# A change to a kernel

A Trainium2 kernel in Tile. Each change is traced through the code before it is run; then its result is given, and at the end why.

## The inputs

From the reference program:

~~~python
D_MODEL = 1024
BATCH = 1
SEQ = 256
DEPTH = 1
HEAD_DIM = 128
MOBA_HEADS = 6
MOBA_BLOCK = 256
MOBA_TOPK = 3
MOBA_QCHUNK = 32
GMLP_GROUPS = 6
GMLP_GROUP_DIM = 128
GMLP_CHUNK = 128
XATTN_HEADS = 4
MEM_LEN = 256
ROPE_THETA = 500000.0
ROT_DIM = HEAD_DIM // 4
EPS = 1e-6
A_WIDTH = MOBA_HEADS * HEAD_DIM
B_WIDTH = GMLP_GROUPS * GMLP_GROUP_DIM
C_WIDTH = XATTN_HEADS * HEAD_DIM
IN_SPLITS = (A_WIDTH, A_WIDTH, A_WIDTH, A_WIDTH, B_WIDTH, B_WIDTH, B_WIDTH, C_WIDTH, C_WIDTH, D_MODEL, D_MODEL, D_MODEL)
IN_WIDTH = 4 * A_WIDTH + 3 * B_WIDTH + 2 * C_WIDTH + 3 * D_MODEL
kernel_name = "hybrid_moba_gmlp_xattn_gated_layer"
_drawn_inputs = setup_inputs
def setup_inputs(seed: int = 0) -> dict:
    key = jax.random.key(seed)
    ks = jax.random.split(key, 16)
    f32 = jnp.float32
    def nrm(k, shape, fan_in):
        return jax.random.normal(k, shape, f32) * (fan_in ** -0.5)
    def gain(k, shape):
        return 1.0 + 0.1 * jax.random.normal(k, shape, f32)
    return {
        "x": jax.random.normal(ks[0], (BATCH, SEQ, D_MODEL), f32),
        "mem": jax.random.normal(ks[1], (BATCH, MEM_LEN, D_MODEL), f32),
        "norm_g": gain(ks[2], (DEPTH, D_MODEL)),
        "mem_norm_g": gain(ks[3], (DEPTH, D_MODEL)),
        "final_norm_g": gain(ks[4], (D_MODEL,)),
        "w_in": nrm(ks[5], (DEPTH, D_MODEL, IN_WIDTH), D_MODEL),
        "w_mem_kv": nrm(ks[6], (DEPTH, D_MODEL, 2 * C_WIDTH), D_MODEL),
        "gmlp_ln_g": gain(ks[7], (DEPTH, B_WIDTH)),
        "w_spatial": nrm(ks[8], (DEPTH, GMLP_GROUPS, GMLP_CHUNK, GMLP_CHUNK), GMLP_CHUNK),
        "b_spatial": gain(ks[9], (DEPTH, GMLP_GROUPS, GMLP_CHUNK)),
        "w_branch_a": nrm(ks[10], (DEPTH, A_WIDTH, D_MODEL), A_WIDTH),
        "w_branch_b": nrm(ks[11], (DEPTH, B_WIDTH, D_MODEL), B_WIDTH),
        "w_branch_c": nrm(ks[12], (DEPTH, C_WIDTH, D_MODEL), C_WIDTH),
        "w_out": nrm(ks[13], (DEPTH, D_MODEL, D_MODEL), D_MODEL),
    }
def setup_inputs(seed=0):
    import zlib
    import numpy as np
    out = dict(_drawn_inputs(seed))
    spreads = {}
    factors = {'mem_norm_g': 8.0, 'gmlp_ln_g': 2.676, 'b_spatial': 4.25}
    for name, (base, spread) in spreads.items():
        noise = np.random.default_rng([zlib.crc32(name.encode()), seed]).standard_normal(out[name].shape)
        drawn = base * np.exp(spread * noise) if base else spread * noise
        out[name] = __import__('jax').numpy.asarray(drawn.astype(out[name].dtype))
    for name, factor in factors.items():
        out[name] = (out[name] * factor).astype(out[name].dtype)
    return out
~~~

## The kernel

This version passes the check below. Parts that the changes do not touch are left out, as marked.

~~~python
from contextlib import ExitStack
import numpy as np
import concourse.bass as bass
import concourse.tile as tile
from concourse import mybir
from concourse._compat import with_exitstack
from concourse.masks import make_identity
F32 = mybir.dt.float32
F32R = mybir.dt.float32r
BF16 = mybir.dt.bfloat16
AF = mybir.ActivationFunctionType
OP = mybir.AluOpType
AX = mybir.AxisListType
PSUM = bass.MemoryType.PSUM
D = 1024
S = 256
KD = D // 128
HA, GB, HC = 6, 6, 4
# ... lines 19 to 22 left out
CH = 1024
PIECE = 2 * CH
NG = 2 * KD
class Clock:
# ... lines 27 to 29 left out
        self.at, self.last, self.table = 0.0, None, AF.Sqrt
    def begin(self, ready=0.0):
        self.at, self.last = ready, None
    def step(self, eng, cost):
        hop = 0.0 if self.last in (None, eng) else 0.35 if self.last == "pe" else 0.08
        self.at = self.t[eng] = max(self.t[eng], self.at + hop) + cost
        self.last = eng
# ... lines 37 to 61 left out
        self.real, self.eng, self.clock = real, eng, clock
# ... lines 63 to 71 left out
class Units:
    def __init__(self, clock, ahead):
        self.clock, self.ahead = clock, ahead
        self.todo, self.done, self.end = [], {}, {}
    def add(self, name, fn, after=(), cost=(0, 0, 0, 0), gap=0, before=(), first=False, urgent=False):
        engines = [e for e, x in zip(("pe", "dve", "act", "pool"), cost) if x] or ["none"]
        unit = (name, fn, tuple(after), engines, gap, tuple(before), urgent)
        self.todo.insert(0 if first else len(self.todo), unit)
    def mark(self, name, i, end=None):
        self.done[name] = i
        self.end[name] = self.clock.at if end is None else end
    def slot(self, i, pe):
        k, now = self.clock, self.clock.t["pe"]
        rest = []
        todo, self.todo = self.todo, []
        for u in todo:
            name, fn, after, engines, gap, before, urgent = u
            ok = pe == (engines[0] == "pe") and all(a in self.done and self.done[a] + gap <= i for a in after) \
                and all(a in self.done for a in before)
            if ok:
                ready = max([self.end[a] for a in after] + [0.0])
                e = engines[0]
                if e == "pe":
                    ok = ready + 1.5 <= k.t["pe"]
                elif e != "none":
                    ok = ready <= max(k.t[e], now) + 0.05
                ok = ok and (urgent or all(k.t[e] - now <= self.ahead[e] for e in engines if e in self.ahead))
            if ok:
                k.begin(ready)
                fn()
                self.mark(name, i)
            else:
                rest.append(u)
        self.todo += rest
    def force(self, i, *names):
        for name in names:
            if name in self.done:
                continue
            u = next(u for u in self.todo if u[0] == name)
            self.force(i, *u[2], *u[5])
            if name in self.done:
                continue
            self.todo.remove(u)
            self.clock.begin(max([self.end[a] for a in u[2]] + [0.0]))
            u[1]()
            self.mark(name, i)
            print("FORCED", i, name)
@with_exitstack
def tile_hybrid_layer(ctx: ExitStack, tc: tile.TileContext, xw, memT, mem, x, fin_g, ln_g, w, w_sp, b_sp, rope, out):
    nc = tc.nc
    clock = Clock()
    pe, act_, dve, pool = (Timed(e, n, clock) for e, n in
                           ((nc.tensor, "pe"), (nc.scalar, "act"), (nc.vector, "dve"), (nc.gpsimd, "pool")))
    ctx.enter_context(tc.manual_schedule())
    const = ctx.enter_context(tc.tile_pool(name="const", bufs=1))
    act = ctx.enter_context(tc.tile_pool(name="act", bufs=1))
    wts = ctx.enter_context(tc.tile_pool(name="wts", bufs=1))
    work = ctx.enter_context(tc.tile_pool(name="work", bufs=2))
    psum = ctx.enter_context(tc.tile_pool(name="psum", bufs=1, space=PSUM))
    V = {}
# ... lines 132 to 141 stand in the diff
        return slice(h * 128, (h + 1) * 128)
    RAW, SPL, LEAD = 3, 4, 3
    raw, hi, lo = {}, {}, {}
    def raw_alloc(j):
        raw[j] = wts.tile([128, PIECE], F32, name="raw", tag="raw", bufs=RAW)
    def load_part(j, a, b):
        src = bass.AP(tensor=w.tensor, offset=w.offset + j * 128 * PIECE + a, ap=[[PIECE, 128], [1, b - a]])
        nc.sync.dma_start(raw[j][:, a:b], src)
    free = {}
    def load(j):
        free["d", j] = max(clock.t["pe"], free.get(("w", 2 * (j - RAW) + 1), 0.0)) + 5.0
        raw_alloc(j)
        load_part(j, 0, PIECE)
# ... lines 155 to 171 stand in the diff
            clock.begin(free["h", c])
            split_lo(c)
            free["w", c] = clock.at + 0.08
    def split2(src, dh, dl):
        act_.activation(dh, src, AF.Copy)
        dve.tensor_tensor(dl, src, dh.bitcast(F32), OP.subtract)
    XW = S + 512
    st = [act.tile([128, NG + 4 * XW], F32, name="st0", tag="p1"), act.tile([128, 4 * XW], F32, name="st1", tag="p2")]
    gain = st[0][:, 0:NG]
    gains = const.tile([128, NG], F32, name="gains")
    def st_k(k, a, b):
        o = (NG if k < 4 else 0) + (k % 4) * XW
        return st[k // 4][:, o + a:o + b]
    def load_st(queue, k, a, b):
        o = 0 if k < 4 else -NG - 4 * XW
        row, at = (NG + XW, 0) if k == 0 else (XW, 128 * (NG + k * XW))
        a, b = (a and a + NG, b + NG) if k == 0 else (a, b)
        src = bass.AP(tensor=xw.tensor, offset=xw.offset + at + a, ap=[[row, 128], [1, b - a]])
        o += NG + k * XW if k else 0
        queue.dma_start(st[k // 4][:, o + a:o + b], src)
# ... lines 192 to 204 left out
    V["xk"] = act.tile([128, 2, D], F32, name="xk", tag="xr")
# ... lines 206 to 218 left out
    hh = act.tile([128, KD, S], F32R, name="hh", tag="hh")
    hl = act.tile([128, KD, S], F32R, name="hl", tag="hl")
    def sq_tile():
        return work.tile([128, S], F32, name="sq", tag="sq", bufs=2)
# ... lines 223 to 226 left out
    bc = {}
    def row_squares(src, acc, junk):
        act_.activation(junk, src, AF.Square, accum_out=acc)
    def rms_rows(acc, dst):
        rt = work.tile([128, 2], F32, name="rt", tag="rt")
        act_.activation(rt, acc, AF.Sqrt, bias=eps, scale=1.0 / D)
# ... lines 233 to 238 left out
    def rms_bcast(name):
# ... lines 240 to 242 left out
        bc[name] = work.tile([128, S], F32, name="bc", tag="ssq", bufs=2)
        act_.activation(bc[name], p[:, 0:S], AF.Copy, scale=SCALE if name == "m" else 1.0)
    def gain_hi(src, g, dh):
        act_.activation(dh, src, AF.Copy, scale=g)
    def gain_lo(src, g, dh, dl):
        dve.scalar_tensor_tensor(dl, src, g, dh.bitcast(F32), op0=OP.mult, op1=OP.subtract)
    for c in range(4):
        split_alloc(c)
    for k in range(KD):
        c, a, g = k // 2, (k % 2) * 512, gain[:, k:k + 1]
        clock.begin(3.6 + 1.2 * k)
        if k < 2:
            dve.tensor_scalar(hh[:, k, :], x_k(k), g, None, op0=OP.mult)
        for o, e in (((0, 256), (256, 512)) if k == 0 else ((0, 512),)):
            act_.activation(hi[c][:, a + o:a + e], st_k(k, S + o, S + e), AF.Copy)
        if k >= 2:
            gain_hi(x_k(k), g, hh[:, k, :])
        gain_lo(x_k(k), g, hh[:, k, :], hl[:, k, :])
        dve.tensor_tensor(lo[c][:, a:a + 512], st_k(k, S, XW), hi[c][:, a:a + 512].bitcast(F32), OP.subtract)
    dve.tensor_copy(gains, gain)
    chunks = []
    for g in range(3):
        chunks += [("tok", "vvb", g * 512, 2 * i) for i in range(4)]
    light = [("fea", "ub", g) for g in range(GB)] + [("fea", "ga", g) for g in range(HA)]
    for h in range(HA):
        chunks += [("fea", "q", h), ("fea", "k", h)] + light[2 * h:2 * h + 2]
    chunks += [("fea", "qc", h) for h in range(HC)]
    chunks += [("fea", "mk", h) for h in range(HC)]
# ... lines 271 to 287 stand in the diff
    def mm3(p, s_hi, s_lo, m_hi, m_lo, first, last):
        pe.matmul(p, s_hi, m_hi, start=first, stop=False)
        pe.matmul(p, s_hi, m_lo, start=False, stop=False)
        pe.matmul(p, s_lo, m_hi, start=False, stop=last)
    def scaled_lo(dl, p, f, dh):
        dve.scalar_tensor_tensor(dl, p, f, dh.bitcast(F32), op0=OP.mult, op1=OP.subtract)
    def sub_lo(dl, p, dh):
        dve.tensor_tensor(dl, p, dh.bitcast(F32), OP.subtract)
    def later(name, fn, *args, cost=(0, 0.5, 0, 0), after=()):
        after = list(after) or [f"c{now[0]}"]
        U.add(name, lambda: fn(*args), cost=cost, after=after, first=True)
    def mm_tok(c):
        _, name, o, k0 = chunks[c]
# ... lines 301 to 307 stand in the diff
                parts = (((hh, hi, 0, 256), (hh, hi, 256, 512)) if k == 0 else ((hh, hi, 0, 512),)) \
                    + ((hl, hi, 0, 512), (hh, lo, 0, 512))
                for n, (src, wt, a, b) in enumerate(parts):
                    for t in range(2):
                        pe.matmul(acc[name, o][t][:, a:b], src[:, k, tsl(t)],
                                         wt[c][:, i * 512 + a:i * 512 + b], start=k + n == 0,
                                         stop=k == KD - 1 and n == len(parts) - 1)
                continue
            for t in range(2):
                mm3(acc[name, o][t], sh[:, k, tsl(t)], sl[:, k, tsl(t)], hi[c][:, i * 512:(i + 1) * 512],
                    lo[c][:, i * 512:(i + 1) * 512], k == 0, k == KD - 1)
        if k0 + 2 == KD and name == "vvb":
            U.add(f"ev{o}", lambda: evict_v(o), after=["xrms", f"c{c}"] + ([f"ev{o - 512}"] if o else []),
                  cost=(0, 0, 1.2, 0), first=True)
        elif k0 + 2 == KD and name == "sig":
            for t in range(2):
# ... lines 324 to 329 stand in the diff
                p, f = acc[name, o][t], rstm[:, t:t + 1]
# ... lines 331 to 336 stand in the diff
            slot_tile("v0", [128, 2, AW], "v0", F32R)
            slot_tile("v1", [128, AW], "v1")
            slot_tile("vb", [128, 2, BW], "vb")
        for t in range(2):
            p, f = acc["vvb", o][t], rstd[:, t:t + 1]
            n = max(0, min(512, AW - o))
            if n and t == 0:
                h, l = V["v0"][:, 0, o:o + n], V["v0"][:, 1, o:o + n]
                act_.activation(h, p[:, 0:n], AF.Copy, scale=f)
                later(f"v0l{o}", scaled_lo, l, p[:, 0:n], f, h)
            elif n:
# ... lines 348 to 353 stand in the diff
        dve.tensor_tensor(t, big, dh.bitcast(F32), OP.subtract)
        dve.tensor_tensor(dl, t, small, OP.add)
    def halves(name, dst, big, small):
        act_.activation(dst, small, AF.Copy)
        U.mark(name + "'", now[0])
# ... lines 359 to 365 stand in the diff
                mm3(p, hi[c][:, hsl(k)], lo[c][:, hsl(k)], V["mh"][:, k, :], V["ml"][:, k, :], k == 0, k == KD - 1)
        else:
            for k in range(KD):
                pe.matmul(p, hi[c][:, hsl(k)], V["nx"][:, k].rearrange("p a s -> p (a s)"), start=k == 0, stop=False)
                pe.matmul(p[:, S:2 * S], lo[c][:, hsl(k)], V["nh"][:, k, :], start=False, stop=k == KD - 1)
            big, small = p[:, 0:S], p[:, S:2 * S]
        if name in ("q", "k"):
            if name == "q" and h == 0:
                slot_tile("qk", [128, HA, 2, S], "p1")
            U.mark(f"{name}{h}'", now[0])
            U.add(f"{name}{h}", lambda: dve.tensor_reduce(V["qk"][:, h, int(name == "k"), :], p.rearrange(
                "p (a s) -> p s a", a=2), axis=AX.X, op=OP.add), after=[f"{name}{h}'"], cost=(0, 0.7, 0, 0), first=True)
        elif name in ("qc", "mk"):
            if name == "qc" and h == 0:
                slot_tile("cx", [128, 3, HC, S], "p2", F32R)
                slot_tile("qcl", [128, HC, S], "och", F32R)
            if name == "mk" and h == 0:
                slot_tile("mkl", [128, HC, S], "ocl", F32R)
            if name == "qc":
                act_.activation(V["cx"][:, 0, h, :], big, AF.Copy)
# ... lines 386 to 396 left out
        elif name in ("ga", "gc"):
            if h == 0:
                slot_tile(name, [128, HA if name == "ga" else HC, S], name)
# ... lines 400 to 416 left out
        return bass.AP(tensor=a.tensor, offset=a.offset, ap=[[0, 128], [1, n]])
# ... lines 418 to 432 left out
            row_squares(V["xk"][:, t, :], ssx[:, t:t + 1], act.tile([128, D], F32, name="jx", tag=("och", "ocl")[t]))
# ... lines 434 to 440 left out
    for k in range(KD):
        U.add(f"nxh{k}", urgent=True, fn=lambda k=k: gain_hi(x_k(k), gain[:, k:k + 1], V["nh"][:, k, :]), cost=(0, 0, 0.4, 0),
              after=[f"nm{k}", "nxa"])
        U.add(f"nxl{k}", urgent=True, fn=lambda k=k: gain_lo(x_k(k), gain[:, k:k + 1], V["nh"][:, k, :],
                                               V["nl"][:, k, :]), cost=(0, 0.4, 0, 0),
              after=[f"nxh{k}"])
    U.add("consts", setup_consts, after=["xrms"])
    def load_mem():
        for i in range(2):
            slot_tile(f"mt{i}", [128, KD // 2, S], f"mr{i}")
            nc.sync.dma_start(V[f"mt{i}"], memT[:, 4 * i:4 * i + 4, :])
        for t, g in enumerate(("och", "ocl")):
            slot_tile(f"mm{t}", [128, D], g)
            nc.sync.dma_start(V[f"mm{t}"], mem[:, t, :])
    def mem_alloc():
        slot_tile("mh", [128, KD, S], "hh", F32R)
        slot_tile("ml", [128, KD, S], "hl", F32R)
    def mem_k(k):
        return V[f"mt{k // 4}"][:, k % 4, :]
    U.add("load_mem", load_mem, after=["consts"])
    for t in range(2):
        U.add(f"msq{t}", lambda t=t: row_squares(V[f"mm{t}"], ssm[:, t:t + 1], V[f"mm{t}"]), after=["load_mem"],
              gap=6 + t, cost=(0, 0, 1.1, 0))
    U.add("mrow", lambda: (rms_rows(ssm, rstm), rms_diag(rstm, "m")), after=["msq0", "msq1"],
          cost=(0, 0.6, 0.3, 0))
# ... lines 466 to 475 stand in the diff
        i = 2 * (h % 2) + a
        pool.tensor_copy(ST["r", h // 2][32 * i:32 * i + 32, :], V["qk"][0:32, h, a, :])
    def turn(g):
        q = ST["r", g]
        sh = work.tile([128, S], F32, name="rs", tag="rs", bufs=1)
        dve.stream_shuffle(sh, q, [(i + 16) % 32 for i in range(32)])
        dve.tensor_tensor(sh, sh, trig[:, 1], OP.mult)
        dve.tensor_tensor(q, q, trig[:, 0], OP.mult)
        dve.tensor_tensor(q, q, sh, OP.add)
    def turn_back(h):
        for a in range(2):
            i = 2 * (h % 2) + a
            pool.tensor_copy(V["qk"][0:32, h, a, :], ST["r", h // 2][32 * i:32 * i + 32, :])
    def transpose4(p, blocks):
        for j, src in enumerate(blocks):
            pe.transpose(p[:, hsl(j)], src, ident)
    def softmax_exp(kind, h):
        nm, sign, srcs = ST[kind + "m", h]
        sm = work.tile([128, 2], F32, name="sm", tag="sm", bufs=4)
        p = work.tile([128, 512], F32, name="p", tag="p", bufs=3)
        off = [0, srcs[0].shape[-1], srcs[0].shape[-1] + srcs[1].shape[-1]]
        for t in range(2):
            act_.activation(p[:, off[t]:off[t + 1]], srcs[t], AF.Exp, bias=nm[:, t:t + 1], scale=sign,
                                 accum_out=sm[:, t:t + 1])
        ST[kind, h] = p, sm, off
    def softmax_norm(kind, h):
        p, sm, off = ST[kind, h]
        rc = work.tile([128, 2], F32, name="rc", tag="rc", bufs=3)
        dve.reciprocal(rc, sm)
        for t in range(2):
            pt = p[:, off[t]:off[t + 1]]
# ... lines 507 to 513 stand in the diff
        qk, qh, ql = ST["q", h]
        sub_lo(ql, qk, qh)
    def a_scores(h):
        q = V["qk"][:, h]
        _, qh, ql = ST["q", h]
# ... lines 519 to 532 stand in the diff
        ps, pth, ptl = ST[kind + "T", h]
        sub_lo(ptl[:, 0:n], ps[:, 0:n], pth[:, 0:n])
    def a_pT(h):
        p = ST["a", h][0]
        ps = bank()
        transpose4(ps, [p[:, hsl(j)] for j in range(3)])
        pth = p_tiles("a", h, ps)
        act_.activation(pth[:, 0:S], ps[:, 0:S], AF.Copy)
        ST["a1", h] = work.tile([128, 128], F32, name="pt1", tag="pt1", bufs=2)
        act_.activation(ST["a1", h], ps[:, S:S + 128], AF.Copy)
    def a_pv(h):
        _, pth, ptl = ST["aT", h]
        v0 = V["v0"]
        ps = bank()
        mm3(ps[:, 0:S], v0[:, 0, hsl(h)], v0[:, 1, hsl(h)], pth[:, 0:S], ptl[:, 0:S], True, False)
        pe.matmul(ps[:, 128:256], V["v1"][:, hsl(h)], ST["a1", h], start=False, stop=True)
        act_.activation(V["qk"][:, h, 0, :], ps[:, 0:S], AF.Copy)
    def back(stage, n):
        n -= 3 if stage == "p" else 2
        return [] if n < 0 else [f"a{stage}{n}" if n < HA else f"c{stage}{n - HA}"]
# ... lines 553 to 568 left out
    for g in range(HA // 2):
        for h in (2 * g, 2 * g + 1):
            for a, n in enumerate("qk"):
                U.add(f"ti{n}{h}", lambda h=h, a=a: turn_in(h, a), after=[f"{n}{h}"], cost=(0, 0, 0, 0.9),
                      before=[f"rope{2 * g - 1}"] if g else [])
# ... lines 574 to 586 left out
    for h in range(HA):
        if h == 2:
            mem_units()
        U.add(f"qsh{h}", lambda h=h: a_split_hi(h), after=[f"rope{h}"], cost=(0, 0, 0.45, 0),
              before=[f"as{h - 2}"] if h > 1 else [])
        U.add(f"qsl{h}", lambda h=h: a_split_lo(h), after=[f"qsh{h}"], cost=(0, 0.5, 0, 0))
        U.add(f"as{h}", lambda h=h: a_scores(h), after=[f"qsl{h}"], cost=(0.55, 0.75, 0, 0),
              before=[f"ae{h - 2}"] if h > 1 else [])
        U.add(f"ae{h}", lambda h=h: softmax_exp("a", h), after=[f"as{h}"], cost=(0, 0, 1.0, 0),
              before=["sqrts"] + back("p", h))
# ... lines 597 to 614 left out
    def c_pv(h):
        _, pth, ptl = ST["cT", h]
# ... lines 617 to 624 left out
    for h in range(HC):
        U.add(f"cs{h}", lambda h=h: c_scores(h), after=[f"qcl{h}", f"mkl{h}"], cost=(0.66, 0.7, 0, 0),
              before=[f"ce{h - 2}"] if h > 1 else [])
        U.add(f"ce{h}", lambda h=h: softmax_exp("c", h), after=[f"cs{h}"], cost=(0, 0, 1.1, 0),
              before=["sqrts"] + back("p", HA + h))
# ... lines 630 to 662 left out
    def two_split(name, views, after):
        def hi_part():
            src, dh, _ = views()
            act_.activation(dh, src, AF.Copy)
        def lo_part():
            src, dh, dl = views()
            dve.tensor_tensor(dl, src, dh.bitcast(F32), OP.subtract)
        U.add(name + "h", hi_part, after=after, cost=(0, 0, 0.5, 0))
        U.add(name, lo_part, after=[name + "h"], cost=(0, 0.6, 0, 0))
# ... lines 672 to 677 left out
    for i in range(3):
        hs = slice(2 * i, 2 * i + 2)
        U.add(f"ga_{i}", lambda hs=hs: gate_unit(V["qk"][:, hs, 0, :], V["ga"][:, hs, :]),
              after=[f"av{2 * i}", f"av{2 * i + 1}", "sga"], cost=(0, 0, 0, 1.2))
        two_split(f"oaT{i}", lambda hs=hs: (V["qk"][:, hs, 0, :], V["ah"][:, hs, :], V["al"][:, hs, :]),
                  [f"ga_{i}", "oaTa"])
    U.add("ocTa", alloc(("och", [128, HC, S], "och", F32R), ("ocl", [128, HC, S], "ocl", F32R)),
          after=[f"cs{h}" for h in range(HC)])
    for i in range(2):
        hs = slice(2 * i, 2 * i + 2)
        U.add(f"gc_{i}", lambda hs=hs: gate_unit(V["oc"][:, hs, :], V["gc"][:, hs, :]),
              after=[f"cv{2 * i}", f"cv{2 * i + 1}", "sgc"], cost=(0, 0, 0, 1.2))
        two_split(f"ocT{i}", lambda hs=hs: (V["oc"][:, hs, :], V["och"][:, hs, :], V["ocl"][:, hs, :]),
                  [f"gc_{i}", "ocTa"])
    for i in range(3):
        U.add(f"mix{i}", lambda i=i: mix_unit(i), after=["lna0", "lna1"], cost=(0.87, 0.7, 0, 0),
              before=[f"cp{HC - 1}"], gap=2)
    for i in range(3):
        U.add(f"mg{i}", lambda i=i: pool.tensor_tensor(
            V["ub"][:, 2 * i:2 * i + 2, :].rearrange("p g s -> p (g s)"),
            V["ub"][:, 2 * i:2 * i + 2, :].rearrange("p g s -> p (g s)"),
            ST["mix", i].rearrange("p g t s -> p (g t s)"), OP.mult), after=[f"mix{i}", f"gu{i}"],
            cost=(0, 0, 0, 1.2))
    U.add("obTa", alloc(("obh", [128, GB, S], "vb", F32R), ("obl", [128, GB, S], "v0", F32R)), after=["mix0", "mix1", "mix2"])
    for i in range(3):
# ... lines 703 to 728 stand in the diff
        if k == n - 1:
# ... lines 730 to 740 stand in the diff
    def mm_out(c, t, a=0, b=512):
# ... lines 742 to 748 stand in the diff
                hi[c][:, i * 512 + a:i * 512 + b], lo[c][:, i * 512 + a:i * 512 + b], k == 0, k == KD - 1)
    def out_part(col, t, a, b, i):
        z = V["xk"][:, t, col * 512 + a:col * 512 + b]
        dve.tensor_tensor(z, acc[col, t, a][:, a:b], z, OP.add)
        jk = work.tile([128, 512], F32, name="jk", tag="p", bufs=3)
        if (col, t, b) == (1, 1, 512):
            dve.tensor_tensor_reduce(jk[:, 0:b - a], z, z, 1.0, 0.0, OP.mult, OP.add, ss[:, t, i:i + 1])
        else:
            act_.activation(jk[:, 0:b - a], z, AF.Square, accum_out=ss[:, t, i:i + 1])
    def out_gain(t, a, b):
        z = V["xk"][:, t, a:b]
        pool.tensor_tensor(z, z, V["fing"][:, a:b], OP.mult)
    def out_bias(t, n):
        s = ss[:, t, 0:1]
        if n == 3:
            dve.tensor_tensor(fb[:, 2:3], s, ss[:, t, 1:2], OP.add)
            s = fb[:, 2:3]
        dve.tensor_scalar(fb[:, t:t + 1], s, 1.0 / D, EPS, op0=OP.mult, op1=OP.add)
    def out_store(t, n):
        rt = work.tile([128, 1], F32, name="rt1", tag="rt1")
        act_.activation(rt, ss[:, t, n - 1:n], AF.Sqrt, bias=fb[:, t:t + 1], scale=1.0 / D)
        rf = work.tile([128, 1], F32, name="rf", tag="rf")
        dve.reciprocal(rf, rt)
        z = V["xk"][:, t, :]
        act_.activation(z[:, 0:448], z[:, 0:448], AF.Copy, scale=rf)
        dve.tensor_scalar(z[:, 448:768], z[:, 448:768], rf, None, op0=OP.mult)
        dve.scalar_tensor_tensor(z[:, 768:D], z[:, 768:D], rf, V["fing"][:, 768:D], op0=OP.mult, op1=OP.mult)
# ... lines 776 to 818 stand in the diff
        out_part(col, 0, 0, 512, col)
        if col == 0:
            out_gain(0, 0, 512)
            out_bias(0, 2)
    out_gain(0, 512, 768)
    for i in range(2):
        mm_out(c0 + i, 1)
    out_store(0, 2)
    out_part(0, 1, 0, 512, 0)
    out_gain(1, 0, 512)
    for n in range(2):
        for i in range(2):
            mm_out(c0 + 2 + i, 1, n * 256, n * 256 + 256)
# ... lines 832 to 836 left out
def kernel(x, mem, norm_g, mem_norm_g, final_norm_g, w_in, w_mem_kv, gmlp_ln_g, w_spatial, b_spatial,
           w_branch_a, w_branch_b, w_branch_c, w_out):
    import concourse.bacc as bacc
    from concourse.bass_utils import run_bass_kernel_spmd
    def tr(a):
        return a[0].T.reshape(KD, 128, S).transpose(1, 0, 2)
    x, mem = np.asarray(x), np.asarray(mem)
    wi = np.asarray(w_in)[0]
    col = {}
    o = 0
    for nm, n in (("qa", AW), ("ka", AW), ("va", AW), ("ga", AW), ("ub", BW), ("vb", BW), ("gb", BW),
                  ("qc", CW), ("gc", CW), ("ma", D), ("mb", D), ("mc", D)):
        col[nm] = wi[:, o:o + n]
        o += n
    def tok(m):
        r = m.reshape(2, 4, 128, m.shape[1] // 512, 512).transpose(3, 0, 2, 1, 4)
        return r.reshape(-1)
    def fea(m):
        r = m.reshape(KD, 128, m.shape[1] // 256, 2, 128).transpose(2, 1, 3, 0, 4)
        return r.reshape(-1)
    light = np.concatenate([col["ub"], col["ga"]], axis=1).reshape(D, HA, 2, 128)
# ... lines 858 to 870 stand in the diff
    xw = np.concatenate([tr(x), first], axis=2)
    xw = [np.concatenate([gains, xw[:, 0]], axis=1)] + [xw[:, k] for k in range(1, KD)]
    pos = np.arange(S, dtype=np.float32)
    inv = (np.float32(500000.0) ** (-np.arange(0, 32, 2, dtype=np.float32) / np.float32(32))).astype(np.float32)
    ang = inv[:, None] * pos[None, :]
    cs, sn = np.cos(ang).astype(np.float32), np.sin(ang).astype(np.float32)
    rope = np.tile(np.stack([np.concatenate([cs, cs]), np.concatenate([-sn, sn])], axis=1), (4, 1, 1))
    arrays = {
        "xw": np.concatenate([a.reshape(-1) for a in xw]),
        "memT": np.ascontiguousarray(tr(mem)),
        "mem": np.ascontiguousarray(mem[0].reshape(2, 128, D).transpose(1, 0, 2)),
        "x": np.ascontiguousarray(x[0].reshape(2, 128, D).transpose(1, 0, 2)),
        "fin_g": np.ascontiguousarray(final_norm_g), "ln_g": np.ascontiguousarray(np.asarray(gmlp_ln_g)[0]),
        "w": w,
        "w_sp": np.ascontiguousarray(np.asarray(w_spatial)[0].transpose(2, 0, 1)),
        "b_sp": np.ascontiguousarray(np.asarray(b_spatial)[0]),
        "rope": np.ascontiguousarray(rope),
    }
    nc = bacc.Bacc("TRN2", target_bir_lowering=False, num_devices=1, dynamic_dma_scratch_size=2048)
    feed, args = {}, []
    for nm, a in arrays.items():
        feed[f"in_{nm}_dram"] = a
        args.append(nc.dram_tensor(f"in_{nm}_dram", a.shape, mybir.dt.from_np(a.dtype), kind="ExternalInput").ap())
    args.append(nc.dram_tensor("out_0_dram", (128, 2, D), F32, kind="ExternalOutput").ap())
# ... lines 895 to 899 left out
~~~

## The check

Each version is built for the chip and then run in the instruction-level simulator with its race detector on. The run must end, and the outputs must be finite and agree with the reference within bounds. A version can fail by a data race, a semaphore race, a deadlock, NaN or inf, wrong values, a read of memory that it has not written, or a refusal by the build. The simulator fills memory that was never written with NaN and refuses most reads of bytes that still belong to an earlier tile. Tile gives a tile its slot at its first write; tiles of one tag take their slots in the order in which the code first writes them, while other ready work may be reordered; a deadlock over slots is found when the kernel is built.

## Change 1, to the kernel above

~~~diff
--- before.py
+++ after.py
@@ -132,10 +132,20 @@
     def slot_tile(name, shape, tag, dt=F32):
         V[name] = act.tile(shape, dt, name=name, tag=tag)
         return V[name]
-    def bank():
-        return psum.tile([128, 512], F32, name="aux", tag="aux", bufs=4)
-    def acc_bank():
-        return psum.tile([128, 512], F32, name="acc", tag="acc", bufs=4)
+    turn_of, held = list(range(8)), set()
+    def bank(hold=None):
+        i = next(i for i in turn_of if i not in held)
+        turn_of.remove(i)
+        turn_of.append(i)
+        if hold:
+            held.add(i)
+            V["bank", hold] = i
+        return psum.tile([128, 512], F32, name="acc", tag=f"b{i}")
+    def let_go(hold):
+        i = V.pop(("bank", hold))
+        held.discard(i)
+        turn_of.remove(i)
+        turn_of.append(i)
     def tsl(t):
         return slice(t * 128, (t + 1) * 128)
     def hsl(h):
@@ -155,17 +165,21 @@
     def split_alloc(c):
         hi[c] = wts.tile([128, CH], F32R, name="hi", tag="hi", bufs=SPL)
         lo[c] = wts.tile([128, CH], F32R, name="lo", tag="lo", bufs=SPL)
-    def split_hi(c, a=0, b=CH):
-        o = (c % 2) * CH
-        act_.activation(hi[c][:, a:b], raw[c // 2][:, o + a:o + b], AF.Copy)
-    def split_lo(c, a=0, b=CH):
-        o = (c % 2) * CH
-        dve.tensor_tensor(lo[c][:, a:b], raw[c // 2][:, o + a:o + b], hi[c][:, a:b].bitcast(F32),
-                                OP.subtract)
-    def split(c, part):
+    def source(c):
+        if isinstance(c, int):
+            o = (c % 2) * CH
+            return raw[c // 2][:, o:o + CH]
+        return quad_source(*c)
+    def split_hi(c):
+        split_alloc(c)
+        act_.activation(hi[c], source(c), AF.Copy)
+    def split_lo(c):
+        dve.tensor_tensor(lo[c], source(c), hi[c].bitcast(F32), OP.subtract)
+    def split(j, part):
+        c = steps[j][1] if steps[j][0] == "F" else steps[j][1:]
         if part == "hi":
-            clock.begin(max(free.get(c - SPL, 0.0), free["d", c // 2]))
-            split_alloc(c)
+            landed = free["d", c // 2] if steps[j][0] == "F" else free.get(("r", c)) or free["R", QUARTER[c[0]]]
+            clock.begin(max(free.get(j - SPL, 0.0), landed))
             split_hi(c)
             free["h", c] = clock.at + 0.08
         else:
@@ -271,17 +285,28 @@
     chunks += [("tok", "mv", 0, 2 * i) for i in range(4)]
     chunks += [("fea", "gc", g) for g in range(HC)]
     chunks += [("fea", "gb", g) for g in range(GB)]
-    for g in range(6):
+    def branch(br, half, n):
+        return [("br", br, half, k) for k in range(0, n, 2)]
+    for g in range(2):
         chunks += [("tok", "sig", g, 2 * i) for i in range(4)]
-    n_in = len(chunks)
-    for half in range(2):
-        chunks += [("br", half, i) for i in range(KD)]
+    chunks += branch("a", 0, HA) + branch("a", 1, HA)
+    n_plain = len(chunks)
+    for g in range(2, 4):
+        chunks += [("tok", "sig", g, 2 * i) for i in range(4)]
+    chunks += branch("b", 0, GB) + branch("b", 1, GB) + branch("c", 0, HC) + branch("c", 1, HC)
     n_br = len(chunks)
     for kh in range(2):
         for c in range(2):
             chunks += [("out", c, kh * 4), ("out", c, kh * 4 + 2)]
     n_all = len(chunks)
     n_pieces = n_all // 2
+    fast = [("S", p, n) for p in ("p1", "p5", "p2", "p3", "p6", "p7", "p4") for n in range(2)]
+    steps = [("F", c) for c in range(n_plain)]
+    for i, p in enumerate(fast):
+        steps += [("F", n_plain + i), p]
+    steps += [("F", c) for c in range(n_plain + len(fast), n_all)]
+    at = {stp: i for i, stp in enumerate(steps)}
+    QUARTER = {"p1": 0, "p2": 2, "p3": 3}
     acc, ST = {}, {}
     U = Units(clock, {"dve": 2.4, "act": 2.4, "pool": 6.0})
     now = [0]
@@ -301,7 +326,7 @@
         sh, sl = {"mv": ("mh", "ml"), "sig": ("nh", "nl")}.get(name, (None, None))
         sh, sl = (V[sh], V[sl]) if sh else (hh, hl)
         if k0 == 0:
-            acc[name, o] = [bank(), bank()] if o == 1024 else [acc_bank(), acc_bank()]
+            acc[name, o] = [bank((name, o, t)) for t in range(2)]
         for i in range(2):
             k = k0 + i
             if c < 4:
@@ -324,6 +349,7 @@
                 if o == 0:
                     slot_tile(f"sig{t}", [128, 6, 512], f"p{1 + t}")
                 act_.activation(V[f"sig{t}"][:, o, :], acc[name, o][t], AF.Sigmoid)
+                let_go((name, o, t))
         elif k0 + 2 == KD:
             slot_tile("mvl", [128, 2, CW], "mr0", F32R)
             for t in range(2):
@@ -331,6 +357,7 @@
                 h, l = V["cx"][:, 2, 2 * t:2 * t + 2, :].rearrange("p a b -> p (a b)"), V["mvl"][:, t, :]
                 act_.activation(h, p, AF.Copy, scale=f)
                 later(f"mvl{t}", scaled_lo, l, p, f, h)
+                let_go((name, o, t))
             U.mark(f"{name}.{o}", now[0])
     def evict_v(o):
         if o == 0:
@@ -348,6 +375,7 @@
                 act_.activation(V["v1"][:, o:o + n], p[:, 0:n], AF.Copy, scale=f)
             if n < 512:
                 act_.activation(V["vb"][:, t, o + n - AW:o + 512 - AW], p[:, n:512], AF.Copy, scale=f)
+            let_go(("vvb", o, t))
         U.mark(f"vvb.{o}", now[0])
     def two_lo(dl, big, small, dh):
         t = work.tile([128, S], F32, name="tl", tag="sq", bufs=2)
@@ -359,7 +387,7 @@
         U.add(name, lambda: dve.tensor_tensor(dst, dst, big, OP.add), after=[name + "'"], cost=(0, 0.42, 0, 0), first=True)
     def mm_fea(c):
         _, name, h = chunks[c]
-        p = acc_bank()
+        p = bank()
         if name == "mk":
             p = p[:, 0:S]
             for k in range(KD):
@@ -466,10 +494,8 @@
     U.add("mrms", lambda: rms_bcast("m"), after=["mrow"], gap=2, cost=(0.5, 0, 0.4, 0))
     U.add("gmlp", setup_gmlp, after=["load_mem"], gap=4)
     def load_fin():
-        slot_tile("fing", [128, D], "ga")
+        slot_tile("fing", [128, D], "mr0")
         nc.sync.dma_start(V["fing"], rows(fin_g, D))
-        V["xk"] = act.tile([128, 2, D], F32, name="xk2", tag="xr")
-        nc.sync.dma_start(V["xk"], x)
     def turn_in(h, a):
         if (h % 2, a) == (0, 0):
             ST["r", h // 2] = work.tile([128, S], F32, name="rq", tag="rq", bufs=1)
@@ -507,7 +533,10 @@
             pool.tensor_scalar(pt, pt, rc[:, t:t + 1], None, op0=OP.mult)
     def a_split_hi(h):
         qk = V["qk"][:, h].rearrange("p a s -> p (a s)")[:, 128:512]
-        qh, ql = (work.tile([128, 384], F32R, name=n, tag=n, bufs=2) for n in ("qh", "ql"))
+        if h == 0:
+            slot_tile("aw", [128, 2, 2, 384], "aw", F32R)
+            slot_tile("sc", [128, 2, 384], "sc")
+        qh, ql = (V["aw"][:, h % 2, i] for i in range(2))
         act_.activation(qh, qk, AF.Copy)
         ST["q", h] = (qk, qh, ql)
     def a_split_lo(h):
@@ -519,14 +548,16 @@
         ps = bank()
         pe.matmul(ps[:, 0:128], q[:, 0, 0:128], q[:, 1, 0:128], start=True, stop=True)
         mm3(ps[:, 128:384], qh[:, 0:128], ql[:, 0:128], qh[:, 128:384], ql[:, 128:384], True, True)
-        sc = work.tile([128, 384], F32, name="sc", tag="sc", bufs=2)
+        sc = V["sc"][:, h % 2]
         mx = work.tile([128, 2], F32, name="mx", tag="mx", bufs=4)
         for t, (a, b) in enumerate(((0, 128), (128, 384))):
             m = mask[:, 128:256] if t == 0 else mask
             dve.tensor_tensor_reduce(sc[:, a:b], ps[:, a:b], m, -SCALE, -NEG, OP.add, OP.min, mx[:, t:t + 1])
         ST["am", h] = (mx, -1.0, (sc[:, 0:128], sc[:, 128:384]))
     def p_tiles(kind, h, ps):
-        pth, ptl = (work.tile([128, 512], F32R, name=n, tag=n, bufs=2) for n in ("pth", "ptl"))
+        if (kind, h) == ("a", 0):
+            slot_tile("pt", [128, 2, 2, 512], "pt", F32R)
+        pth, ptl = (V["pt"][:, (h + HA * (kind == "c")) % 2, i] for i in range(2))
         ST[kind + "T", h] = (ps, pth, ptl)
         return pth
     def p_lo(kind, h, n):
@@ -703,26 +734,103 @@
         hs = slice(2 * i, 2 * i + 2)
         two_split(f"obT{i}", lambda hs=hs: (V["ub"][:, hs, :], V["obh"][:, hs, :], V["obl"][:, hs, :]),
                   [f"mg{i}", "obTa"])
-    U.add("fin", load_fin, after=["oaT0", "oaT1", "oaT2", "gu0", "gu1", "gu2"], gap=2)
-    BR = [("a", k) for k in range(HA)] + [("b", k) for k in range(GB)] + [("c", k) for k in range(HC)]
+    U.add("fin", load_fin, after=["ocT0", "ocT1"], gap=2)
+    R = {}
+    def quad_sum(i):
+        if i == 0:
+            sx = slot_tile("sxa", [128, 3, 4, 128], "aw")
+            V["sx"] = [sx[:, j] for j in range(3)] + [slot_tile("sxb", [128, 4, 128], "sc")]
+        h, l = (V[n].bitcast(F32) for n in ("nh", "nl"))
+        s1, s2, s3, s4 = V["sx"]
+        def part(m, r, c):
+            return m[:, 4 * c:4 * c + 4, tsl(r)]
+        args = [(s1, part(h, 1, 0), part(h, 1, 1), OP.subtract), (s1, s1, part(l, 1, 0), OP.add),
+                (s1, s1, part(l, 1, 1), OP.subtract), (s2, s1, part(h, 0, 0), OP.subtract),
+                (s2, s2, part(l, 0, 0), OP.subtract), (s4, s2, part(h, 0, 1), OP.add), (s4, s4, part(l, 0, 1), OP.add),
+                (s3, part(h, 0, 0), part(h, 1, 0), OP.subtract), (s3, s3, part(l, 0, 0), OP.add),
+                (s3, s3, part(l, 1, 0), OP.subtract)][i]
+        pool.tensor_tensor(*args)
+    def quad_part(n, i):
+        j = i + 4 * (n == "sl")
+        return V[f"sq{j // 3}"][:, j % 3] if j < 3 else V[f"sq{(j + 1) // 2 - 1}"][:, (j + 1) % 2] if j < 7 else V["sq4"][:, 0]
+    def quad_alloc():
+        for j, (n, tag) in enumerate(((3, "ga"), (2, "mr1"), (2, "gc"), (1, "v1"))):
+            slot_tile(f"sq{j if j < 3 else 4}", [128, n, 4, 128], tag, F32R)
+    for i in range(10):
+        U.add(f"sx{i}", lambda i=i: quad_sum(i), after=[f"sx{i - 1}"] if i else ["nxl7", "mk3"], gap=1 if i else 0,
+              before=[f"ae{h}" for h in range(HA)] + ["lna0", "lna1"], cost=(0, 0, 0, 1.2))
+    U.add("quads", quad_alloc, after=["ga_0", "ga_1", "ga_2", "ocT0", "ocT1", "av5"])
+    for i in (0, 1, 3, 2):
+        U.add(f"quadh{i}", lambda i=i: act_.activation(quad_part("sh", i), V["sx"][i], AF.Copy),
+              after=["quads", f"sx{(2, 4, 9, 6)[i]}"], cost=(0, 0, 0.65, 0))
+        U.add(f"quadl{i}", lambda i=i: dve.tensor_tensor(quad_part("sl", i), V["sx"][i], quad_part("sh", i).bitcast(F32),
+                                                         OP.subtract), after=[f"quadh{i}"], cost=(0, 0.7, 0, 0))
+    def quarter(name, tag, q):
+        R[name] = act.tile([128, PIECE], F32, name=f"r{name}", tag=tag)
+        src = bass.AP(tensor=w.tensor, offset=w.offset + (n_pieces + q) * 128 * PIECE, ap=[[PIECE, 128], [1, PIECE]])
+        nc.gpsimd.dma_start(R[name], src)
+        free["R", name] = max(clock.t["pe"], clock.at) + 6.0
+    U.add("r0", lambda: quarter(0, "xr", 0), after=["gu0", "gu1", "gu2"])
+    U.add("r1", lambda: quarter(1, "pt", 1), after=["r0"] + [f"cv{h}" for h in range(HC)])
+    def quad_source(p, n):
+        return R[{"p2": 2, "p3": 3, "p7": 1}.get(p, 0)][:, n * CH:(n + 1) * CH]
+    def quad_add(p, n):
+        pair = {"p5": (0, 1), "p6": (0, 3), "p7": (1, 3), "p4": (0, 2)}.get(p)
+        if pair:
+            clock.begin(max(free["R", m] for m in pair))
+            d, e = (R[m][:, n * CH:(n + 1) * CH] for m in pair)
+            dve.tensor_tensor(d, d, e, OP.add)
+            free["r", (p, n)] = clock.at + 0.08
+    def mm_fast(p, n):
+        if n == 0 and p in ("p1", "p2", "p5"):
+            b = {"p1": "x", "p2": "z", "p5": "y"}[p]
+            acc[b] = bank(b)
+        b = acc[{"p2": "z", "p5": "y", "p3": "y"}.get(p, "x")]
+        passes = []
+        for i in range(2):
+            k = 2 * n + i
+            if p in ("p1", "p2", "p4"):
+                kk, t = (k, 0) if p == "p1" else (k + 4, int(p == "p4"))
+                a_hi, a_lo = V["nh"][:, kk, tsl(t)], V["nl"][:, kk, tsl(t)]
+            else:
+                a_hi, a_lo = (quad_part(m, {"p5": 0, "p6": 1, "p7": 2, "p3": 3}[p])[:, k] for m in ("sh", "sl"))
+            passes += [(0, a_hi, hi[p, n], i), (0, a_lo, hi[p, n], i), (1, a_hi, lo[p, n], i)]
+        passes.sort(key=lambda x: x[0])
+        for m, (_, a, t, i) in enumerate(passes):
+            pe.matmul(b, a, t[:, i * 512:(i + 1) * 512], start=n + m == 0 and p in ("p1", "p2", "p5"),
+                      stop=n == 1 and m == 5, skip_group_check=p in ("p6", "p7", "p4", "p3"))
+    def fast_out(p):
+        x, y, z = (acc.get(m) for m in "xyz")
+        b, i, op = {"p1": (x, 0, None), "p2": (z, 0, OP.add), "p5": (y, 3, None), "p3": (y, 1, None),
+                    "p6": (x, 1, OP.subtract), "p7": (x, 3, OP.subtract), "p4": (x, 2, None)}[p]
+        g = V[f"sig{i // 2}"][:, 4 + i % 2]
+        if p == "p4":
+            act_.activation(g, b, AF.Sigmoid)
+        elif op is None:
+            act_.activation(g, b, AF.Copy)
+        else:
+            dve.tensor_tensor(g, g, b, op)
+            U.mark("g" + p, now[0])
+            U.add(f"s{p}", lambda: act_.activation(g, g, AF.Sigmoid), after=["g" + p], cost=(0, 0, 0.65, 0), first=True)
+        if p in ("p2", "p3", "p4"):
+            let_go({"p2": "z", "p3": "y", "p4": "x"}[p])
     def y_split(half, i):
         p = bank()
         transpose4(p, [V[f"sig{t}"][:, half, (2 * i + a) * 128:(2 * i + a + 1) * 128] for a in range(2) for t in range(2)])
         k = 4 * half + 2 * i
         split2(p.rearrange("p (k s) -> p k s", k=2), V["yh"][:, k:k + 2, :], V["yl"][:, k:k + 2, :])
     def mm_br(c):
-        _, half, part = chunks[c]
-        if half == 0 and part == 0:
+        _, br, half, k0 = chunks[c]
+        if (br, half, k0) == ("c", 0, 0):
             nc.scalar.preload_act_table(AF.Sqrt)
             y = slot_tile("y", [128, 2, KD, S], "nx", F32R)
             V["yh"], V["yl"] = y[:, 0], y[:, 1]
-        src = {"a": (V["ah"], V["al"], HA, 0), "b": (V["obh"], V["obl"], GB, 2),
-               "c": (V["och"], V["ocl"], HC, 4)}
+        sh, sl, n, gi = {"a": (V["ah"], V["al"], HA, 0), "b": (V.get("obh"), V.get("obl"), GB, 2),
+                         "c": (V["och"], V["ocl"], HC, 4)}[br]
+        if k0 == 0:
+            acc[br] = [bank((br, t)) for t in range(2)]
         for i in range(2):
-            br, k = BR[2 * part + i]
-            sh, sl, n, gi = src[br]
-            if k == 0:
-                acc[br] = [acc_bank(), acc_bank()]
+            k = k0 + i
             for t in range(2):
                 mm3(acc[br][t], sh[:, k, tsl(t)], sl[:, k, tsl(t)], hi[c][:, i * 512:(i + 1) * 512],
                     lo[c][:, i * 512:(i + 1) * 512], k == 0, k == n - 1)
@@ -730,11 +838,12 @@
             for t in range(2):
                 y, sig = (V[f"sig{t}"][:, g + half, :] for g in (0, gi))
                 dve.tensor_tensor(sig, acc[br][t], sig, OP.mult)
+                let_go((br, t))
                 if br != "a":
                     dve.tensor_tensor(y, y, sig, OP.add)
             if br == "c":
                 for i in range(2):
-                    U.add(f"yt{half}{i}", lambda half=half, i=i: y_split(half, i), after=[f"c{c}"], gap=2,
+                    U.add(f"yt{half}{i}", lambda half=half, i=i: y_split(half, i), after=[f"c{c}"], gap=1,
                           cost=(0.44, 0.6, 0.6, 0))
     ss = const.tile([128, 2, 4], F32, name="ss")
     fb = const.tile([128, 4], F32, name="fb")
@@ -742,7 +851,7 @@
         _, col, k0 = chunks[c]
         n = (col, t, a if (col, t) == (1, 1) else 0)
         if n not in acc:
-            acc[n] = bank() if n == (1, 1, 256) or not col else acc_bank()
+            acc[n] = bank(n)
         for i in range(2):
             k = k0 + i
             mm3(acc[n][:, a:b], V["yh"][:, k, tsl(t)], V["yl"][:, k, tsl(t)],
@@ -776,43 +885,65 @@
         nc.sync.dma_start(out[:, t, 448:768], z[:, 448:768])
         nc.scalar.dma_start(out[:, t, 0:448], z[:, 0:448])
         nc.sync.dma_start(out[:, t, 768:D], z[:, 768:D])
-    needs = {("fea", "q"): [f"nxl{k}" for k in range(KD)], ("fea", "mk"): [f"mxl{k}" for k in range(KD)] + ["mrms"],
-             ("tok", "sig", 0, 6): [f"oaT{i}" for i in range(3)] + [f"cv{h}" for h in range(HC)],
-             ("br", 0): [f"ocT{i}" for i in range(2)] + [f"obT{i}" for i in range(3)]}
-    for c in range(n_br + 4):
-        now[0] = c
-        s = c + LEAD
-        if c < 8:
-            U.slot(c, False)
-        if s > 3:
-            split(s, "hi")
-        if c >= 8:
-            U.slot(c, False)
-        U.force(c, *needs.get(chunks[c][:2], ()), *needs.get(chunks[c], ()))
-        if s > 3:
-            split(s, "lo")
+    needs = {("fea", "q", 0): [f"nxl{k}" for k in range(KD)], ("fea", "mk", 0): [f"mxl{k}" for k in range(KD)] + ["mrms"],
+             ("br", "a", 0, 0): [f"oaT{i}" for i in range(3)],
+             ("S", "p5", 0): ["quadl0"], ("S", "p6", 0): ["quadl1"], ("S", "p7", 0): ["quadl2"], ("S", "p3", 0): ["quadl3"],
+             ("br", "b", 0, 0): [f"obT{i}" for i in range(3)], ("br", "c", 0, 0): [f"ocT{i}" for i in range(2)]}
+    wants = {("p1", 0): ["r0"], ("p5", 0): ["r1"]}
+    last = at["F", n_br + 3]
+    for i, stp in enumerate(steps[:last + 1]):
+        now[0] = i
+        j = i + LEAD
+        if i < 8:
+            U.slot(i, False)
+        U.force(i, *wants.get(steps[j][1:], ()))
+        if j > 3:
+            split(j, "hi")
+        if i >= 8:
+            U.slot(i, False)
+        U.force(i, *needs.get(stp if stp[0] == "S" else chunks[stp[1]], ()))
+        if j > 3:
+            split(j, "lo")
+        ahead = steps[min(j + 2, len(steps) - 1)]
+        if ahead[0] == "S":
+            U.force(i, *wants.get(ahead[1:], ()))
+            quad_add(*ahead[1:])
+        if steps[j] == ("S", "p4", 1):
+            V["xk"] = act.tile([128, 2, D], F32, name="xk2", tag="xr")
+            nc.gpsimd.dma_start(V["xk"], x)
+        s = steps[j][1] if steps[j][0] == "F" else 0
         if s % 2 == 1 and 3 < s // 2 + 2 < n_pieces:
             load(s // 2 + 2)
-        kind = chunks[c][0]
-        clock.begin(free.get(("w", c), 0.0))
-        if kind == "tok":
-            mm_tok(c)
-        elif kind == "fea":
-            mm_fea(c)
-        elif kind == "br":
-            mm_br(c)
+        if stp[0] == "S":
+            clock.begin(free["w", stp[1:]])
+            mm_fast(*stp[1:])
+            free[i] = clock.t["pe"]
+            if stp[2] == 1:
+                fast_out(stp[1])
         else:
-            mm_out(c, 0)
-            for a, b in (((0, 256), (256, 512)) if chunks[c][1] else ((0, 512),)):
-                mm_out(c, 1, a, b)
-        free[c] = clock.t["pe"]
-        U.mark(f"c{c}", c, free[c] + 0.35)
-        U.slot(c, True)
+            c = stp[1]
+            kind = chunks[c][0]
+            clock.begin(free.get(("w", c), 0.0))
+            if kind == "tok":
+                mm_tok(c)
+            elif kind == "fea":
+                mm_fea(c)
+            elif kind == "br":
+                mm_br(c)
+            else:
+                mm_out(c, 0)
+                for a, b in (((0, 256), (256, 512)) if chunks[c][1] else ((0, 512),)):
+                    mm_out(c, 1, a, b)
+            free[i] = clock.t["pe"]
+            U.mark(f"c{c}", i, free[i] + 0.35)
+            if chunks[c] == ("br", "a", 1, HA - 2):
+                quarter(2, "hh", 2)
+                quarter(3, "hl", 3)
+        U.slot(i, True)
     assert not U.todo, [u[0] for u in U.todo]
     c0 = n_br + 4
-    if c0 + LEAD < n_all:
-        split(c0 + LEAD, "hi")
-        split(c0 + LEAD, "lo")
+    split(at["F", c0 + LEAD], "hi")
+    split(at["F", c0 + LEAD], "lo")
     for col in range(2):
         for i in range(2):
             mm_out(c0 + 2 * col + i, 0)
@@ -858,13 +989,18 @@
     qk = np.concatenate([col["qa"].reshape(D, HA, 1, 128), col["ka"].reshape(D, HA, 1, 128), light],
                         axis=2).reshape(D, 4 * AW)
     wkv = np.asarray(w_mem_kv)[0]
-    br = np.concatenate([np.asarray(w_branch_a)[0], np.asarray(w_branch_b)[0], np.asarray(w_branch_c)[0]], axis=0)
-    br = br.reshape(4, 4, 128, 2, 512).transpose(3, 0, 2, 1, 4)
+    ba, bb, bc = (np.asarray(m)[0].reshape(-1, 2, 128, 2, 512).transpose(3, 0, 2, 1, 4).reshape(2, -1, 128, 1024)
+                  for m in (w_branch_a, w_branch_b, w_branch_c))
+    br = np.concatenate([bb[0], bb[1], bc[0], bc[1]], axis=0)
+    br = br.reshape(-1, 2, 128, 1024).transpose(0, 2, 1, 3).reshape(-1)
+    def quads(m):
+        return m.reshape(2, 4, 128, 2, 512).transpose(0, 3, 2, 1, 4).reshape(-1)
     wo = np.asarray(w_out)[0].reshape(2, 4, 128, 2, 512).transpose(0, 3, 2, 1, 4)
     w = np.concatenate([
         tok(np.concatenate([col["va"], col["vb"]], axis=1)), fea(qk), fea(col["qc"]), fea(wkv[:, :CW]),
         tok(wkv[:, CW:]), fea(col["gc"]), fea(col["gb"]),
-        tok(np.concatenate([col["ma"], col["mb"], col["mc"]], axis=1)), br.reshape(-1), wo.reshape(-1)])
+        tok(col["ma"]), np.concatenate([ba[0], ba[1]], axis=0).reshape(-1, 2, 128, 1024).transpose(0, 2, 1, 3).reshape(-1),
+        tok(col["mb"]), br, wo.reshape(-1), quads(col["mc"])])
     gains = np.concatenate([np.asarray(norm_g)[0].reshape(KD, 128).T, np.asarray(mem_norm_g)[0].reshape(KD, 128).T],
                            axis=1)
     first = w[:2 * 128 * PIECE].reshape(2, 128, 4, 512).transpose(1, 0, 2, 3).reshape(128, KD, 512)
~~~

### Trace

1. Hunks in order.
 - `bank`/`acc_bank` (tags `aux`, `acc`, 4 bufs each) become eight tags `b0`..`b7` with holds and `let_go`.
 - `split` now takes a step index; `split_alloc` moves into `split_hi`.
 - The chunk list is reordered; the third gate matrix leaves it and becomes 14 `("S", p, n)` steps.
 - `let_go` is added after `sig`, `mv` and `vvb` evictions; `mm_fea` uses `bank()`.
 - `fing` moves from tag `ga` to `mr0`; the reload of `xk` moves.
 - `qh/ql`, `sc` and `pth/ptl` become `act` tiles `aw`, `sc`, `pt`.
 - The quadrant sums, quarters `R` (tags `xr`, `pt`, `hh`, `hl`), `mm_fast` and `fast_out` are new.
 - `mm_br`, `mm_out`, the main loop, `needs` and the host weight order change.

2. Algebra. `quads` stores q = 2*khalf + column half, so R0..R3 are B11, B12, B21, B22. `quad_sum` gives s1 = A21-A22, s2 = s1-A11, s4 = s2+A12, s3 = A11-A21. `quad_add` gives t1 = B11+B12, t2 = t1+B22, t3 = B12+B22, t4 = t2+B21.
 - C11 = p1+p2 = A11B11+A12B21.
 - C12 = p5+p3-(p1+p6): p5-p6 = A11t1-s2B22. Adding s4B22 and subtracting A11B11 leaves A11B12+A12B22.
 - C22 = p5-(p1+p6+p7) = A21B12+A22B22.
 - C21 = p1+p6+p7+A22t4 = A21B11+A22B21.
 The destinations `V[f"sig{i // 2}"][:, 4 + i % 2]` match these. The products are right.

3. Do the in-place adds destroy a quarter before its split reads it? Let base = n_plain; p1 stands at base+1 and base+3, p5 at base+5 and base+7. `quad_add(p5,0)` runs when j = base+3. The split of (p1,0) came at j = base+1, and that of (p1,1) just before. It touches only columns 0:1024. (p5,1) is added at j = base+7-2 = base+5, after (p1,1). R0 is next altered for p6, after both p5 splits, and for p4 after p6. R1 is altered for p7 after p5 used it. R2 and R3 stay raw for p2 and p3. Closed by this order.

4. Are clock keys and arrivals set? `split` for p5, p6, p7, p4 finds `free["r", c]`, set two steps earlier; p1, p2, p3 find `free["R", ...]`. R0 is forced through `wants` for p1, R1 before `quad_add(p5,0)`. R2 and R3 are issued after the chunk `("br","a",1,4)`, step base-1, while p2's split is at i = base+6. All writers precede their readers.

5. Operand slots. `quad_part` for `sh` 0,1,2 gives sq0 columns 0,1,2; 3 gives sq1[0]. For `sl`: 4 gives sq1[1], 5 and 6 give sq2[0], sq2[1], 7 gives sq4[0]. `quad_alloc` makes widths 3,2,2,1 named sq0, sq1, sq2, sq4. `sx` indices (2,4,9,6) are the final writes of s1, s2, s3, s4. `needs` forces quadl0, quadl1, quadl2, quadl3 for p5, p6, p7, p3. The map is one to one.

6. Space and tags. `aw` is 2*2*384*4 = 6144 bytes, as the former two tags; `sc` 3072 and `pt` 8192 likewise. `sxa` is 6144, `sxb` 2048. sq0 6144 equals `ga`; sq1 and sq2 4096 fit `mr1` and `gc`; sq4 2048 fits `v1` (3072). Quarters of 8192 fit `xr`, `pt`, `hh`, `hl`. Growth is nil. `quads` waits for the gates, ocT and av5, the visible readers of `ga`, `gc`, `v1`. `sx0` waits for every `ae`, the last readers of `sc`.

7. `nx`: y takes the slot of nh/nl. Chunks after n_plain are sig 8, branch b 6, c 4. The 14 S steps alternate with the first 14, so p4,1 precedes the first c chunk. No later read of nh remains.

8. PSUM. Eight tags of one bank equal the former eight. The most held: vvb six, leaving two; during S steps x, y, z plus a pair, five, leaving three; in the out part five. `next(...)` always finds a bank. Could a bank be reused while a delayed reader is unissued? `let_go` puts it at the end of the turn, and `later` units go to the front of the list for the following slot. For the vvb evictions the released pair stands behind at least two free banks. That stays a matter of modelled time, not a hard bar.

9. Accumulation: x begins at p1 with `start`, and p6, p7, p4 add with `start=False`. The Trainium skill's PSUM page says a matmul without the first flag accumulates where bits are set, and that a synchronised mid-group read is permitted. No other tile shares the held bank, so no bit is cleared. Tile orders `fast_out`'s reads against the later matmuls.

10. Splits: step j allocates the slot of step j-4 = i-1, whose matmuls are already issued. Steps 0..3 were allocated at the start. The last in-loop j is n_br+6's step, and n_br+7 follows after the loop. Weights on the host follow ma, a, mb, b+c, out, then quads, so piece n_pieces+q is right.

11. Forces dropped: the old `("tok","sig",0,6)` forced oaT and cv before `sig0`/`sig1` take `p1`/`p2` from qk and cx. Now oaT is forced only at branch a. If an oaT unit were still unissued at that sig chunk, its ACT read of qk would stand behind the sig write, which waits for that read: a cycle. Between the mv chunks and this point stand 4 gc, 6 gb and 4 sig chunks, a long span for the units. The printed lines do not fix whether the old force ever fired, so this stays open but not shown.

12. Sigmoid units: `sp7` is added at base+23 and its value is read at base+31 (c half 1). Eight slots remain, and sp6 and sp2 have comparable or more room. `yt` half 0 is ready after base+29, gap 1, and a chunk of 12 matmuls of 512 columns exceeds the 1.5 margin, so it lands before out at base+32.

13. The reload of xk is emitted at j = p4,1, after the last split of R0, so `xr` is free. `fing` in `mr0` follows ocT, and hence the reads of mvl.

14. Weighing: no certain fault emerged. The riskiest access is the first write of `sig0` over qk, resting on the modelled schedule, followed by bank reuse. The new product's algebra, slots and order close. The forecast is a pass, with deadlock as the main alternative.

Verdict before the run: it passes the check (chance of passing: 66 in 100).

### Result

The version passed the check.

## Why change 1 passed

A near version deadlocked:

~~~text
DeadlockException: Deadlock detected!
Tile sxa_1568 (needed by I-1695, InstTensorTensor from kernel.py::68) is waiting for a slot of tag 'aw' of pool 'act' (bufs=1); all of that tag's slots are held by sxa_1567.
Tile raw_2227 (needed by I-2228, InstDMACopy from kernel.py::159) is waiting for a slot of tag 'raw' (without tag= or offset=, a tile's tag is its name) of pool 'wts' (bufs=3); all of that tag's slots are held by raw_2089, raw_2138, raw_2179.
If the tiles on a line above must be live at the same time, raise bufs= for their tag or give some of them another tag.
  line 1030, in kernel: with tile.TileContext(nc) as tc:
~~~

From that version to this one:

~~~diff
--- before.py
+++ after.py
@@ -739,5 +739,6 @@
     def quad_sum(i):
         if i == 0:
-            V["sx"] = [slot_tile("sxa", [128, 3, 4, 128], "aw")[:, j] for j in range(3)] + [slot_tile("sxb", [128, 4, 128], "sc")]
+            sx = slot_tile("sxa", [128, 3, 4, 128], "aw")
+            V["sx"] = [sx[:, j] for j in range(3)] + [slot_tile("sxb", [128, 4, 128], "sc")]
         h, l = (V[n].bitcast(F32) for n in ("nh", "nl"))
         s1, s2, s3, s4 = V["sx"]
~~~

The place that could most easily break is the allocation in `quad_sum(0)`. Tag `aw` of pool `act` has `bufs=1`, and `V["sx"]` needs three slices of one tile. The line `sx = slot_tile("sxa", [128, 3, 4, 128], "aw")` calls `slot_tile` once, outside the comprehension, so s1, s2 and s3 are views of one tile. That tile takes the slot that the `aw` tile of the head splits had.

The near version wrote `slot_tile("sxa", ...)[:, j] for j in range(3)`. The call is evaluated for every j, giving three tiles with one tag. The message shows two of them: `sxa_1568` waits for a slot of `aw` that `sxa_1567` holds. The ids fit s1 in `sxa_1567` and s2 in `sxa_1568`: `I-1695` is an `InstTensorTensor`, likely the first write of s2, `(s2, s1, part(h, 0, 0), OP.subtract)`, which reads s1. The first write of s2 itself reads s1, and `quadh0` and `quadl0` read s1 too, so its slot cannot be released first. The `raw_2227` line is likely the stall's knock-on effect.

The deciding rule, from the message and the check's text: tiles live together under one tag need that many slots. Here one tile suffices.

On a chip. No chip run of this version is shown, and a pass in the simulator leaves that open.

The trace in hindsight. The forecast was right, but no step decided this point. Step 6 gives `sxa` as 6144 bytes, which is right for one tile (3*4*128*4), and its "Growth is nil" concerns bytes; it never counted how many times `slot_tile` runs. Of `sx`, step 5 checked only the indices.

Step 8 is right in its count of five for the out part: `mm_out` holds (0,0), (0,1), (1,0), (1,1) at 0 and (1,1) at 256, which is five; the number stands. The result settles the doubts of steps 8 and 11 for this build: neither bank reuse nor the dropped force on `("tok", "sig", 0, 6)` made a cycle. Both rested on modelled time and left-out lines.

To carry over. When a change builds several views with a comprehension, count how often the tile allocation inside it is evaluated, and compare that with `bufs` for the tag and with which of those tiles are read later.
